# A change to a kernel

A Trainium2 kernel in Tile. Each change is traced through the code before it is run; then its result is given, and at the end why.

## The inputs

From the reference program:

~~~python
D_MODEL = 1024
BATCH = 1
SEQ = 256
DEPTH = 1
PLE_DIM = 256
EPS = 1e-6
FOX_HEADS = 8
FOX_HEAD_DIM = 64
FOX_BLOCK = 128
FOX_WIDTH = FOX_HEADS * FOX_HEAD_DIM
GDN_HEADS = 4
GDN_HEAD_DIM = 128
GDN_CONV = 4
GDN_CHUNK = 64
GDN_WIDTH = GDN_HEADS * GDN_HEAD_DIM
N_GROUPS = 4
EXPERTS_PER_GROUP = 8
N_EXPERTS = N_GROUPS * EXPERTS_PER_GROUP
TOP_K_IN_GROUP = 2
EXPERT_FF = 256
IN_SPLITS = (FOX_WIDTH, FOX_WIDTH, FOX_WIDTH, FOX_HEADS, 3 * GDN_WIDTH, GDN_HEADS, GDN_HEADS, GDN_WIDTH, D_MODEL, D_MODEL)
IN_WIDTH = 3 * FOX_WIDTH + FOX_HEADS + 4 * GDN_WIDTH + 2 * GDN_HEADS + 2 * D_MODEL
kernel_name = 'hybrid_fox_gdn_hmoe_block'
_drawn_inputs = setup_inputs
def setup_inputs(seed: int = 0) -> dict:
    key = jax.random.key(seed)
    ks = jax.random.split(key, 24)
    f32 = jnp.float32
    L = DEPTH
    def nrm(k, shape, fan_in):
        return jax.random.normal(k, shape, f32) * fan_in ** -0.5
    def gain(k, shape):
        return 1.0 + 0.02 * jax.random.normal(k, shape, f32)
    dt = jnp.exp(jax.random.uniform(ks[7], (L, GDN_HEADS), f32, minval=math.log(1e-3), maxval=math.log(1e-1)))
    return {
        'x': jax.random.normal(ks[0], (BATCH, SEQ, D_MODEL), f32),
        'p': jax.random.normal(ks[1], (L, BATCH, SEQ, PLE_DIM), f32),
        'g_mix': gain(ks[2], (L, D_MODEL)),
        'w_in': nrm(ks[3], (L, D_MODEL, IN_WIDTH), D_MODEL),
        'b_forget': jax.random.uniform(ks[4], (L, FOX_HEADS), f32, minval=1.0, maxval=6.0),
        'conv_w': nrm(ks[5], (L, GDN_CONV, 3 * GDN_WIDTH), GDN_CONV),
        'a_log': jnp.log(jax.random.uniform(ks[6], (L, GDN_HEADS), f32, minval=1.0, maxval=16.0)),
        'dt_bias': dt + jnp.log(-jnp.expm1(-dt)),
        'g_onorm': gain(ks[8], (L, GDN_HEAD_DIM)),
        'w_o_fox': nrm(ks[9], (L, FOX_WIDTH, D_MODEL), FOX_WIDTH),
        'w_o_delta': nrm(ks[10], (L, GDN_WIDTH, D_MODEL), GDN_WIDTH),
        'w_out': nrm(ks[11], (L, D_MODEL, D_MODEL), D_MODEL),
        'g_ffn': gain(ks[12], (L, D_MODEL)),
        'w_group': nrm(ks[13], (L, D_MODEL, N_GROUPS), D_MODEL),
        'b_group': 0.01 * jax.random.normal(ks[14], (L, N_GROUPS), f32),
        'w_router': nrm(ks[15], (L, D_MODEL, N_EXPERTS), D_MODEL),
        'b_router': 0.01 * jax.random.normal(ks[16], (L, N_EXPERTS), f32),
        'w_gate': nrm(ks[17], (L, N_EXPERTS, D_MODEL, EXPERT_FF), D_MODEL),
        'w_up': nrm(ks[18], (L, N_EXPERTS, D_MODEL, EXPERT_FF), D_MODEL),
        'w_down': nrm(ks[19], (L, N_EXPERTS, EXPERT_FF, D_MODEL), EXPERT_FF),
        'g_ple': gain(ks[20], (L, D_MODEL)),
        'w_ple_gate': nrm(ks[21], (L, D_MODEL, D_MODEL), D_MODEL),
        'w_ple_proj': nrm(ks[22], (L, PLE_DIM, D_MODEL), PLE_DIM),
        'g_final': gain(ks[23], (D_MODEL,)),
    }
def setup_inputs(seed=0):
    import zlib
    import numpy as np
    out = dict(_drawn_inputs(seed))
    spreads = {}
    factors = {'g_onorm': 4.485,
     'b_group': 15.056,
     'b_router': 3.624,
     'g_ple': 61.006,
     'g_final': 8.428,
     'g_ffn': 3.518}
    for name, (base, spread) in spreads.items():
        noise = np.random.default_rng([zlib.crc32(name.encode()), seed]).standard_normal(out[name].shape)
        drawn = base * np.exp(spread * noise) if base else spread * noise
        out[name] = __import__('jax').numpy.asarray(drawn.astype(out[name].dtype))
    for name, factor in factors.items():
        out[name] = (out[name] * factor).astype(out[name].dtype)
    return out
~~~

## The kernel

This version passes the check below. Parts that the changes do not touch are left out, as marked.

~~~python
import concourse.bass as bass
import concourse.tile as tile
from concourse import mybir
import math
from contextlib import ExitStack
F32 = mybir.dt.float32
F32R = mybir.dt.float32r
BF = mybir.dt.bfloat16
I32 = mybir.dt.int32
AF = mybir.ActivationFunctionType
OP = mybir.AluOpType
AX = mybir.AxisListType
# ... lines 13 to 16 left out
T = 256
E = 32
CAP = 64
NSTAY = 7
UNITS = [[0, 1, 2, 3], [4, 5], [6, 7]] + [list(range(e, e + 4)) for e in range(8, E, 4)]
NU = len(UNITS)
WPG = (7, "g")
UE, UL = NU - 2, NU - 1
FEW = 16
# ... lines 26 to 34 left out
def _cols(spec):
    at, n = {}, 0
    for name, w in spec:
        at[name] = (n, n + w)
# ... lines 39 to 45 left out
class Timed:
    def __init__(self, plan, key, eng):
        self.plan, self.key, self.eng = plan, key, eng
# ... lines 49 to 54 left out
    def cost(self, op, a):
# ... lines 56 to 66 left out
        fixed, each = {"S": (0.08, 0.00083), "V": (0.13, 0.00104), "G": (0.15, 0.0025)}[self.key]
# ... lines 68 to 74 left out
        self.at = self.end = 0.0
        self.told, self.runs = {}, []
        self.scale, self.bias = {}, 0.0
        self.P, self.S, self.V, self.G = (Timed(self, k, e) for k, e in zip("PSVG", (nc.tensor, nc.scalar, nc.vector,
                                                                                      nc.gpsimd)))
# ... lines 80 to 85 left out
    def tell(self, name, at=None):
        self.told.setdefault(name, []).append(self.end if at is None else at)
    def after(self, name, n=1):
        return lambda: 0.0 if n <= 0 else self.told[name][n - 1] if len(self.told.get(name, ())) >= n else None
    def add(self, gen, dense=False):
        r = [self.end, None, gen, dense]
        if dense:
            self.runs.append(r)
        else:
            self.runs.insert(sum(not q[3] for q in self.runs), r)
# ... lines 96 to 114 left out
class Ring:
    def __init__(self, nc, plan, queue):
        self.nc, self.plan, self.queue, self.free, self.here, self.cap = nc, plan, list(queue), [], {}, 0
        self.index, self.pieces, self.more = None, None, {}
    def add(self, pool, tag, first, last, kept=0):
        self.free += [(pool, f"{tag}{i}", self.plan.end) for i in range(first, last)]
        self.cap += last - first - kept
        self.pump()
    def take(self, dtype):
        pool, tag, at = self.free.pop(0)
# ... lines 125 to 128 left out
    def pump(self):
        while self.queue:
# ... lines 131 to 136 left out
            else:
                t, slot, at = self.take(F32)
            i = E + k
            if j is not None:
                a, b = (c * D // 2 for c in j)
                self.rows(t[:, a:b], src, self.pieces[j][:, i - FIRST:i - FIRST + 1])
                at = self.more[name, j] = self.plan.load(at, (b - a) * 512)
                if j[0]:
                    continue
            else:
# ... lines 147 to 154 left out
                at = self.plan.load(at, 1 << 20)
# ... lines 156 to 169 left out
        self.plan, self.ring, self.cap, self.ready, self.held = plan, ring, cap, {}, 0
# ... lines 171 to 214 left out
    def there(self, name, j, part=1):
# ... lines 216 to 221 left out
def hybrid_block(tc, x, p_t, w_in, w_o_fox, w_o_delta, w_out, w_gate, w_up, w_down, w_ple_gate,
                 w_ple_proj, g_final, keep_in, mix_in, out, dbg=None):
    nc = tc.nc
    plan = Plan(nc)
    V, S, P, G = plan.V, plan.S, plan.P, plan.G
    tell, after = plan.tell, plan.after
# ... lines 228 to 233 left out
    keep = outer.enter_context(tc.tile_pool(name="keep", bufs=1))
    ring_a = outer.enter_context(tc.tile_pool(name="ring_a", bufs=1))
    NA, NQ, NB, NS = 8, 4, 5, 3
# ... lines 237 to 287 left out
    ma = mixa.enter_context(tc.tile_pool(name="ma", bufs=1, side="right"))
# ... lines 289 to 296 left out
    def K(name):
        a, b = KEEP[name]
        return kp[:, a:b]
    ident = K("ident")
# ... lines 301 to 403 left out
        G.tensor_tensor(lo, w, hi.bitcast(F32), op=OP.subtract)
# ... lines 405 to 423 left out
    slots = [ring_a.tile([128, 2048], F32, name=f"rq{i}") for i in range(NQ)]
# ... lines 425 to 454 left out
        V.tensor_tensor(e12, e12, a12, op=OP.min)
# ... lines 456 to 460 left out
        V.tensor_scalar(u12, e12, 1.0, None, op0=OP.add)
        V.tensor_scalar(beta, beta, 1.0, None, op0=OP.add)
        V.reciprocal(beta, beta)
        V.tensor_scalar(bh, beta, 0.5, None, op0=OP.mult)
# ... lines 465 to 468 left out
        V.tensor_tensor(v12, v12, u12, op=OP.mult)
        yield
        V.tensor_tensor(l12, l12, v12, op=OP.subtract)
        V.scalar_tensor_tensor(l12, a12, 0.0, l12, op0=OP.max, op1=OP.add)
# ... lines 473 to 496 left out
        V.tensor_scalar(causal, K("before"), -BIG, None, op0=OP.mult)
        yield
        tell("qk", plan.end + 2.0)
        V.tensor_tensor(bw, bw, beta, op=OP.mult)
# ... lines 501 to 504 left out
        P.matmul(ps, hi, aH, start=first, stop=False)
        P.matmul(ps, hi, aL, start=False, stop=False)
        P.matmul(ps, lo, aH, start=False, stop=last)
# ... lines 508 to 529 left out
    def conv_evac(dst, base):
        def f(c, ps):
# ... lines 532 to 540 left out
            th = ma.tile([128, T], F32, name="cvt", bufs=2)
# ... lines 542 to 568 left out
        pt = ps_t("nv")
# ... lines 570 to 581 left out
    def dz_evac(c, ps):
        th = ma.tile([128, T], F32, name="cvt", bufs=2)
        S.activation(th, ps, AF.Tanh, scale=0.5)
# ... lines 585 to 590 left out
    def gdn(c):
# ... lines 592 to 632 left out
        S.activation(dt_, dt_, AF.Exp, scale=-1.0)
        yield from until("conv4", 4)
        pt = transposes(kT[:, :, cs])
# ... lines 636 to 645 left out
        pt = transposes(ym)
# ... lines 647 to 649 left out
        pg = gp()
# ... lines 651 to 671 left out
        V.tensor_tensor(x32, ident32.to_broadcast([128, 4, 32]), b32, op=OP.subtract)
# ... lines 673 to 719 left out
        pc = gp()
# ... lines 721 to 725 left out
        if c == 1:
# ... lines 727 to 730 left out
            wt = dm
# ... lines 732 to 734 left out
        pt = transposes(vT[:, :, cs])
# ... lines 736 to 767 left out
        pt = transposes(qT[:, :, cs])
# ... lines 769 to 780 left out
        V.tensor_tensor(dt_, pi, dt_, op=OP.mult)
# ... lines 782 to 797 left out
        pt = transposes(ot)
# ... lines 799 to 807 left out
    def fox(h2):
# ... lines 809 to 819 left out
        def top(ps):
            m = ma.tile([128, 6], F32, name="fmx", bufs=2)
            V.tensor_reduce(m[:, 0:1], ps[:, 0:128], axis=AX.X, op=OP.max, negate=True)
            V.tensor_reduce(m[:, 1:2], ps[:, 128:384], axis=AX.X, op=OP.max, negate=True)
            return m
        def expo(ps, m):
            p = ma.tile([128, 384], F32, name="fpr", bufs=2)
# ... lines 827 to 833 left out
        def turn(p):
            ps = ps_t("fx")
            for i in range(3):
                P.transpose(ps[:, i * 128:(i + 1) * 128], p[:, i * 128:(i + 1) * 128], ident)
            return ps
        def back(ps):
            t = ma.tile([128, 384], F32, name="fpt", bufs=2)
# ... lines 841 to 853 left out
        a = turn(pa)
# ... lines 855 to 857 left out
        b = turn(pb)
# ... lines 859 to 861 left out
        py = ps_t("fx")
        for j in range(2):
            for o in range(2):
                h = 2 * h2 + o
                v = fv[:, j, h * 64:(h + 1) * 64]
                ro = slice(o * 64, (o + 1) * 64)
                p = (ta, tb)[o]
                if j == 0:
                    P.matmul(py[ro, 0:256], v, p[:, 0:256], start=True, stop=False, skip_group_check=True)
                else:
                    P.matmul(py[ro, 128:256], v, p[:, 256:384], start=False, stop=True, skip_group_check=True)
# ... lines 873 to 878 left out
    def more():
# ... lines 880 to 882 left out
        yield after("slots", 2)
# ... lines 884 to 888 left out
    def o_proj(name, aH, aL, evac):
        for i in range(2):
            for j in range(2):
                for c in range(2):
# ... lines 893 to 895 left out
                    cc = slice(c * 128, (c + 1) * 128)
# ... lines 897 to 920 left out
    plan.HOP = 0.6
# ... lines 922 to 929 left out
    mr = outer.enter_context(tc.tile_pool(name="mr", bufs=1, side="right"))
# ... lines 931 to 935 left out
    psp = pps.enter_context(tc.tile_pool(name="psp2", bufs=1, space=PSUM))
    acc = [[ps_t(f"sum{t}{n}") for n in range(2)] for t in range(2)]
    BUFS.update(mm=2)
    count.update(mm=0, pm=0)
    plan.told.pop("mm")
    def fuse_delta(c, ps):
# ... lines 942 to 947 left out
        S.activation(mH, m, AF.Copy, scale=0.5)
        yield
        V.scalar_tensor_tensor(mL, m, 0.5, mH.bitcast(F32), op0=OP.mult, op1=OP.subtract)
        merged.append((mH, mL))
# ... lines 952 to 956 left out
    wrt = K("w_rt").rearrange("p (k c) -> p k c", k=8)
    h2T = tf.rearrange("p h t -> p (h t)").rearrange("p (t k q) -> p t k q", t=2, k=8)
    def out_proj():
        for k, ts in [(k, (0, 1)) for k in range(5)] + [(k, (t,)) for t in range(2) for k in range(5, 8)]:
# ... lines 961 to 964 left out
            for t in ts:
                tt = slice(t * 128, (t + 1) * 128)
# ... lines 967 to 984 left out
    def residual(t):
        for n in range(2):
            yield after(f"acc{t}", n + 1)
            s = slice(n * 512, (n + 1) * 512)
# ... lines 989 to 992 left out
        if t == 0:
            G.tensor_copy(xH[:, 0], parted(0))
# ... lines 995 to 1001 left out
    def lows(t, h):
        k = slice(4 * h, 4 * h + 4)
        V.tensor_tensor(xL[:, t, k], parted(t)[:, k], xH[:, t, k].bitcast(F32), op=OP.subtract)
    def squares(t, n):
        S.activation(dzs[:, 2 * n:2 * n + 2, :].rearrange("p k q -> p (k q)"), xt[:, t, n * 512:(n + 1) * 512],
                     AF.Square, scale=1.0 / 32, accum_out=st2[:, t, n:n + 1])
# ... lines 1008 to 1013 left out
    gr = keep.tile([128, 2, E, 2], F32, name="gr")
    before, first = K("before"), K("first")
# ... lines 1016 to 1026 left out
    def turned(t, n):
        pt = ps_t("mm")
        for kk in range(4):
            P.transpose(pt[:, kk * 128:(kk + 1) * 128], xt[:, t, (4 * n + kk) * 128:(4 * n + kk + 1) * 128], ident)
# ... lines 1031 to 1035 left out
    def last_tile():
# ... lines 1037 to 1050 left out
        for i in range(2):
            m = 128 // len(UNITS[i])
            for o, e in enumerate(UNITS[i]):
                S.activation(d[:, 128 * i + o * m:128 * i + (o + 1) * m], K("slots")[:, 0:m], AF.Square, scale=-1.0,
                             bias=rk[:, 0, e:e + 1])
        S.activation(g0[:, 0].rearrange("p a s -> p (a s)"), d, AF.Relu, scale=-1.0, bias=ones[:, 0:1])
# ... lines 1057 to 1061 left out
            gather(0, k)
        yield from route(1)
        rank(1)
        lows(1, 0)
        for k in range(4, 8):
            gather(0, k)
        places(1)
        yield
# ... lines 1070 to 1076 stand in the diff
    def gather(t, k):
        if t == 0 and k % 2 == 0:
            xb.append(ps_t(f"sum{k // 4}{k // 2 % 2}"))
        for part in (xH, xL):
            P.matmul(xb[k // 2][:, k % 2 * 256:k % 2 * 256 + 256], part[:, t, k, :], g0[:, t].rearrange("p a s -> p (a s)"),
                     start=t == 0 and k % 2 == 0 and part is xH,
                     stop=t == 1 and part is xL, skip_group_check=True)
    def route(t):
        yield after(f"rstd{t}")
        V.scalar_tensor_tensor(lg[:, t, :], pl[t][:, 0:36], st2[:, t, 3:4], K("b_rt"), op0=OP.mult, op1=OP.add)
        g, m, e = g4[:, t], sc[:, t], el[:, t]
        V.tensor_reduce(m[:, 0:1], lg[:, t, 0:4], axis=AX.X, op=OP.max)
        yield
        V.scalar_tensor_tensor(g, lg[:, t, 0:4], m[:, 0:1], K("lead"), op0=OP.is_ge, op1=OP.mult)
        V.tensor_reduce(m[:, 1:2], g, axis=AX.X, op=OP.max)
# ... lines 1092 to 1114 left out
    plan.add(out_proj(), dense=True)
    for t in range(2):
        plan.add(residual(t))
    plan.add(ffn_norm(0))
    plan.add(last_tile())
    G.tensor_tensor(wrt, wrt, K("g_rt")[:, :, None].to_broadcast([128, 8, 36]), op=OP.mult)
    plan.HOP = 0.15
    plan.run()
    dump("x2", xt.rearrange("p t d -> p (t d)"))
    dump("lg", lg.rearrange("p t c -> p (t c)"))
    mixb.close()
# ... lines 1126 to 1132 stand in the diff
    def turn():
        count["ga"] += 1
        return after("ga", count["ga"] - 1)
    total = [[None, None], [None, None]]
    def add_x2():
# ... lines 1138 to 1143 stand in the diff
                            xL[:, t].bitcast(F32).rearrange("p k q -> p q k"), op=OP.add)
            yield
        tell("x2in")
    def weights():
        yield after("X0", 8)
        V.tensor_scalar(sc[:, :, 0:1], m8[:, :, 0:1], -1.0, None, op0=OP.mult)
        V.tensor_reduce(sc[:, :, 1:2], lg[:, :, 0:4], axis=AX.X, op=OP.max, negate=True)
        yield
# ... lines 1152 to 1155 left out
        V.tensor_tensor(tmp, tmp, sel, op=OP.mult)
        V.tensor_reduce(sc[:, :, 3:4], tmp, axis=AX.X, op=OP.add)
# ... lines 1158 to 1162 left out
        V.tensor_tensor(gr[:, :, :, 1], tmp, sc[:, :, 4:5].to_broadcast([128, 2, E]), op=OP.mult)
        V.tensor_scalar(gr[:, :, :, 0], r.to_broadcast([128, 2, E]), 0.5, None, op0=OP.mult)
        tell("weights")
        yield
    so = mo.tile([32, 36], F32, name="so")
    perm = mo.tile([32, E], F32, name="perm")
    rkp = K("before")[:, 0:2 * E].rearrange("p (t e) -> p t e", t=2)
    grp = mo.tile([128, 2, E, 2], F32, name="grp")
# ... lines 1171 to 1173 left out
    idx = mo.tile([128, E], I32, name="idx")
    late = E - FIRST
    late_slots = K("before")[:, 2 * E:2 * E + 32]
    idp = {j: mo.tile([128, late], I32, name=f"idp{j[0]}{j[1]}") for j in dict.fromkeys(PIECES + HALVES)}
    rowf = mo.tile([128, late], F32, name="rowf")
    def order_experts():
        yield after("sel", 2)
        pt = ps_t("dn")
# ... lines 1182 to 1186 left out
        keys, key, at = so[:, 0:32], so[:, 32:33], so[:, 33:34]
        V.scalar_tensor_tensor(key, pt[0:32, 32:33], 64.0, K("base")[0:32, 32:33], op0=OP.mult, op1=OP.add)
        V.scalar_tensor_tensor(keys, pt[0:32, 0:32], 64.0, K("base")[0:32, 0:32], op0=OP.mult, op1=OP.add)
        V.tensor_scalar(keys, keys, key, None, op0=OP.is_gt)
        V.tensor_reduce(at, keys, axis=AX.X, op=OP.add)
        V.tensor_scalar(perm, K("places")[0:32, 0:32], at, None, op0=OP.is_equal)
        yield
        pt = ps_t("dn")
        P.matmul(pt[:, 0:32], K("places")[0:32, 32:33].to_broadcast([32, 128]), perm, start=True, stop=True)
        yield
        V.tensor_scalar(idx, pt[:, 0:32], K("places")[:, 33:34], None, op0=OP.add)
        tell("idx")
        V.tensor_scalar(rowf, pt[:, E - late:E], K("places")[:, 33:34], None, op0=OP.add)
# ... lines 1200 to 1203 left out
        yield from permute(rk, rkp, K("w_rt")[0:32, 0:256])
        tell("rkp")
# ... lines 1206 to 1208 left out
        r = mo.tile([128, 2, 128], F32, name="hidT").rearrange("p k s -> p (k s)")[0:32]
        yield from permute(gr[:, :, :, 1], grp[:, :, :, 1], r)
        V.tensor_copy(grp[:, :, :, 0], gr[:, :, :, 0])
        tell("grp")
        x = so[:, 0:1]
        V.tensor_scalar(x, at, -5.5, None, op0=OP.add)
        V.tensor_tensor(x, x, x, op=OP.mult)
        V.tensor_scalar(so[:, 34:35], x, 4.0, 32.0, op0=OP.is_lt, op1=OP.mult)
        V.tensor_scalar(so[:, 35:36], at, UNITS[UE][0] - 0.5, float(FEW - 32), op0=OP.is_gt, op1=OP.mult)
        V.tensor_tensor(so[:, 34:35], so[:, 34:35], so[:, 35:36], op=OP.add)
        yield
        pt = ps_t("sum00")
        P.matmul(pt[:, 0:32], so[:, 34:35].to_broadcast([32, 128]), ident[0:32, 0:32], start=True, stop=True)
# ... lines 1222 to 1224 left out
        V.tensor_reduce(big[:, 0:1], rko.rearrange("p t e -> p (t e)"), axis=AX.X, op=OP.max)
        yield
        pt = ps_t("sum00")
        P.transpose(pt[0:1, 0:128], big[:, 0:1], ident)
        yield
        V.tensor_reduce(big[0:1, 1:2], pt[0:1, 0:128], axis=AX.X, op=OP.max)
# ... lines 1231 to 1233 left out
    def permute(src, dst, r):
        pt = ps_t("sum01")
        for t in range(2):
            P.transpose(pt[0:32, t * 128:(t + 1) * 128], src[:, t], ident)
        yield
        S.copy(r, pt[0:32, 0:256])
        yield
        for t in range(2):
            P.matmul(pt[:, 256 + t * 32:288 + t * 32], r[:, t * 128:(t + 1) * 128], perm, start=True, stop=True)
        yield
        V.tensor_copy(dst, pt[:, 256:320].rearrange("p (t e) -> p t e", t=2))
# ... lines 1245 to 1265 stand in the diff
            elif i:
                one_hot(g[:, t], ranks[:, t], UNITS[2 * i] + UNITS[2 * i + 1])
            else:
                for u in us:
                    one_hot(g[:, t, u:u + 1], ranks[:, t], UNITS[u])
        if i == 0:
            lows(1, 1)
# ... lines 1273 to 1279 stand in the diff
                    yield turn()
                    pt = ps_t("ga")
# ... lines 1282 to 1293 stand in the diff
                    plan.add(features_of(i, (k - 1, k), X, xb[k // 2]))
                if k < 7:
                    continue
            yield
# ... lines 1298 to 1312 stand in the diff
        yield
    def features_of(i, ks, X, pt):
        pt = pt.rearrange("p (k a s) -> p k a s", k=len(ks), s=128)
        for kk, k in enumerate(ks):
            S.activation(X[:, :, k], pt[:, kk], AF.Copy, scale=K("g_ffn")[:, k:k + 1])
            tell(f"X{i}")
        if i:
            tell("ga")
        yield
# ... lines 1322 to 1328 stand in the diff
                names = [f"{nm}{e}" for e in u]
                yield ring.there(*names)
                yield after("hd", i * j)
                yield after("zl", 2 * (i - 1 - UE))
                w = [ring.get(n).rearrange("p (k f) -> p k f", k=8) for n in names]
# ... lines 1334 to 1342 stand in the diff
                if j == 0:
                    tell("gate")
                    plan.add(silu(i, pg[0]))
            tell("gu")
# ... lines 1347 to 1372 stand in the diff
        tell("ga")
        PR[i] = c
        tell("rows")
        yield
# ... lines 1377 to 1383 stand in the diff
        g = K("w_rt")[:, 0:256].rearrange("p (t c) -> p t c", t=2)
        for t in range(2):
            V.tensor_tensor(g[:, t].rearrange("p (a o s) -> p a o s", a=2, o=4),
                            K("slots")[:, None, None, 0:FEW].to_broadcast([128, 2, 4, FEW]),
                            rkp[:, t, None, UNITS[i][0]:UNITS[i][-1] + 1, None].to_broadcast([128, 2, 4, FEW]), op=OP.is_equal)
        yield
        yield turn()
        pc = ps_t("ga")[:, 0:256]
        for t in range(2):
# ... lines 1393 to 1399 stand in the diff
        yield
    using = []
    def hidden(i, pg):
        u = UNITS[i]
        m = 128 // len(u)
        yield after("rows", i + 1)
        yield after("th", i + 1)
        yield after("hT", i)
        yield after("rkp")
# ... lines 1409 to 1415 stand in the diff
        pt = ps_t("ga")[:, 0:256]
        for k in range(2):
            P.transpose(pt[:, k * 128:(k + 1) * 128], hd.rearrange("p (q k) -> p k q", k=2)[:, k], ident)
        using.pop()
        yield
        yield after("grp")
        hT = mo.tile([128, 2, 128], F32, name="hidT")
        S.copy(hT.rearrange("p k s -> p (k s)"), pt)
# ... lines 1424 to 1433 left out
        for n in range(2):
            if u[0] >= FIRST:
                yield ring.arrived(HALVES[n], *names)
            if i < UE:
                yield after("y", 2 * i + n)
                py = ps_t("dn")
            else:
                yield after("zl", 2 * (i - UE))
                yield (turn() if n else after("y", 2 * i))
                py = ps_t(("dn", "ga")[n])
            for k in range(2):
                for o in range(len(u)):
                    P.matmul(py[o * m:(o + 1) * m, :].rearrange("p (q d) -> p q d", q=2), hT[:, k, o * m:(o + 1) * m],
                             w[o][:, 2 * n:2 * n + 2, k, :], start=k == 0, stop=k == 1, skip_group_check=True)
            plan.add((parts if i < UE else late_parts)(i, n, py))
# ... lines 1449 to 1451 left out
    def parts(i, n, py):
        yield after("cb", 2 * (2 * i + n))
        if i == 0:
            yield after("flag")
            for t in range(2):
                total[t][n] = ps_t(f"sum{t}{n}")
        yH, yL = (mo.tile([128, 512], F32R, name=a) for a in ("yH", "yL"))
        S.copy(yH, py)
        yield
        V.tensor_tensor(yL, py, yH.bitcast(F32), op=OP.subtract)
        tell("y")
        yield
        for t in range(2):
            for y in (yH, yL):
                P.matmul(total[t][n], PR[i][:, t * 128:(t + 1) * 128], y, start=i == 0 and y is yH, stop=i == UE - 1 and y is yL)
            tell("cb")
            if i == UE - 1:
                tell(f"done{t}")
        yield
    def overflow():
        (flat, s1, _), (parts_, s2, _) = ring.take(F32), ring.take(F32R)
        def part(a, n):
            return flat[:, a:a + n]
        X = part(0, 512).rearrange("p (k s) -> p k s", k=8)
        w, tt_, rg, hT = part(512, 512), part(1024, 512), part(1536, 6).rearrange("p (t c) -> p t c", t=2), part(1664, 128)
        wt, oh, prod = part(1792, 2), part(1800, 64).rearrange("p (t e) -> p t e", t=2), part(1864, 64).rearrange("p (t e) -> p t e", t=2)
        g, c, yH, yL = parts_[:, 0:128], parts_[:, 256:512], parts_[:, 512:768], parts_[:, 768:1024]
        n = nc.values_load(flag[0:1, 0:1], min_val=0, max_val=1)
        with tc.If(n > 0):
            V.memset(big[:, 0:1], 1.0)
            V.tensor_copy(rg[:, :, 1:2], gr[:, :, 0, 0:1])
            with tc.For_i(0, E) as e:
# ... lines 1484 to 1486 left out
                for i, src in ((0, rko), (2, gr[:, :, :, 1])):
                    V.tensor_tensor(prod, src, oh, op=OP.mult)
                    V.tensor_reduce(rg[:, :, i:i + 1], prod, axis=AX.X, op=OP.add)
                with tc.For_i(0, T // 64):
                    for t in range(2):
                        V.tensor_scalar(g[:, t * 64:(t + 1) * 64], K("slots"), rg[:, t, 0:1], None, op0=OP.is_equal)
                    V.tensor_scalar(rg[:, :, 0:1], rg[:, :, 0:1], -64.0, None, op0=OP.add)
                    for k in range(8):
# ... lines 1495 to 1500 left out
                        S.activation(X[:, k, :], pt[:, 0:64], AF.Copy, scale=K("g_ffn")[:, k:k + 1])
                    pc = ps_t("ga")
                    for t in range(2):
                        P.transpose(pc[0:64, t * 128:(t + 1) * 128], g[:, t * 64:(t + 1) * 64].bitcast(F32), ident)
                    S.copy(c[0:64], pc[0:64, 0:T])
# ... lines 1506 to 1508 left out
                    V.tensor_copy(wt[0:64], pt[0:64, 0:2])
                    pt = ps_t("ga")
                    pg = [pt[:, 0:256], pt[:, 256:512]]
                    for j, ww in enumerate((w_gate, w_up)):
                        for kc in range(4):
# ... lines 1514 to 1516 left out
                            for k in range(2):
                                P.matmul(pg[j][0:64], X[:, 2 * kc + k, :], wv[:, k, :], start=kc == 0 and k == 0,
                                         stop=kc == 3 and k == 1)
                    th, hd = tt_[0:64, 0:256], tt_[0:64, 256:512]
                    S.activation(th, pg[0][0:64], AF.Tanh, scale=wt[0:64, 0:1])
                    V.scalar_tensor_tensor(th, th, 1.0, pg[0][0:64], op0=OP.add, op1=OP.mult)
                    V.scalar_tensor_tensor(hd, th, wt[0:64, 1:2], pg[1][0:64], op0=OP.mult, op1=OP.mult)
                    pt = ps_t("ga")
                    for k in range(2):
                        P.transpose(pt[:, k * 64:(k + 1) * 64], hd.rearrange("p (q k) -> p k q", k=2)[:, k], ident[0:64, 0:64])
                    S.copy(hT, pt[:, 0:128])
                    for n_ in range(4):
# ... lines 1529 to 1536 left out
                        for t in range(2):
                            for y in (yH, yL):
                                P.matmul(total[t][n_ // 2][:, (n_ % 2) * 256:(n_ % 2 + 1) * 256],
                                         c[0:64, t * 128:(t + 1) * 128], y[0:64], start=False, stop=False, skip_group_check=True)
        return s1, s2
    def crowded():
# ... lines 1543 to 1546 left out
        yield turn()
        ring.cap += 2
        was = dict(plan.free)
        slots = overflow()
        plan.free.update({key: max(was[k] for k in "PSVG") + 4.0 for key in "PSVG"})
        plan.free["D"], plan.end = was["D"], plan.free["P"]
        for slot in slots:
# ... lines 1554 to 1557 left out
    st = mo.tile([128, 2, 12], F32, name="stp")
    ple = []
    def ple_rows():
        yield after("gu", 4)
        ring.cap -= 3
        for _ in range(3):
            yield lambda: ring.free[0][2] if ring.free else None
            ple.append(ring.take(F32)[0])
        pT = ple[1][:, 0:512].rearrange("p (k t) -> p k t", k=2)
        nc.sync.dma_start(pT, p_t.rearrange("(k p) t -> p k t", p=128))
        at = plan.load(plan.end, 1 << 18)
        yield after("group", 3)
        yield ring.there("wpp0")
        yield lambda: at
        wp = ring.get("wpp0").rearrange("p (k c) -> p k c", k=2)
        for t in range(2):
            for n in range(2):
                yield turn()
# ... lines 1576 to 1579 left out
                S.activation(ple[0][:, t * D + n * 512:t * D + (n + 1) * 512], ps, AF.Copy, scale=0.5)
# ... lines 1581 to 1584 left out
    def scaled():
        for k in range(4):
            yield ring.there(f"wpg{k}")
            w = ring.get(f"wpg{k}")
            for j in range(2):
                s, g = slice(j * 1024, (j + 1) * 1024), K("g_ple")[:, 2 * k + j:2 * k + j + 1]
                if j:
                    V.tensor_scalar(w[:, s], w[:, s], g, None, op0=OP.mult)
                else:
                    S.activation(w[:, s], w[:, s], AF.Copy, scale=g)
                tell("wg")
                yield
    def wg(k, n):
        return ring.get(f"wpg{k // 2}")[:, k % 2 * 1024 + n * 512:k % 2 * 1024 + (n + 1) * 512]
# ... lines 1599 to 1605 stand in the diff
    features = []
    def feat(t):
        return features[0][:, t % 2]
    def few(a, k0, k1):
        return a[:, k0:k1, 0:4 * FEW].rearrange("p k (o s) -> p k o s", s=FEW)
    def some(a):
        return a.rearrange("p (k o s) -> p k o s", o=4, s=32)[:, :, :, 0:FEW]
    def x3(t):
        return ple[2][:, t * D:(t + 1) * D]
    def early_features(t):
        yield lambda: 0.0 if len(ple) > 2 and features else None
        for n in range(2):
# ... lines 1618 to 1621 left out
            yield turn()
            pt = ps_t("ga")
            for kk in range(4):
                P.transpose(pt[:, kk * 128:(kk + 1) * 128], x[:, kk * 128:(kk + 1) * 128], ident)
# ... lines 1626 to 1630 left out
    def z_early():
        yield after("gate", UE + 1)
        for t, n, h in ((0, 0, 0), (1, 0, 0), (0, 0, 1), (0, 1, 0), (0, 1, 1), (1, 0, 1), (1, 1, 0), (1, 1, 1)):
            yield after(f"a{t}", max(n, h) + 1)
            if h == 0:
                PR["z", t, n] = ps_t(f"sum{t}{n}")
            for k in range(4 * h, 4 * h + 4):
                yield after("wg", k + 1)
                P.matmul(PR["z", t, n], feat(t)[:, k, :], wg(k, n), start=k == 0, stop=False)
# ... lines 1640 to 1642 left out
    def product(z, a, k, n):
        for j in range(2):
            P.matmul(z[64 * j:64 * j + 64], a[:, k + j, 0:64], wg(k + j, n), start=k == 0, stop=k == 6, skip_group_check=True)
    def late_parts(i, n, py):
        yield after("yT", 2 * (i - UE))
        yield after("lp", 4 * (i - UE))
# ... lines 1649 to 1655 left out
        yield after("zearly", min(i - UE + 1, 2))
        yield after("zl", 2 * (i - UE - 1))
        yield turn()
        pt = ps_t("ga")
        for kk in range(4):
            P.transpose(pt[:, kk * 128:(kk + 1) * 128], y[:, kk * 128:(kk + 1) * 128], ident)
        yield
        S.copy(few(feat(i - UE), 4 * n, 4 * n + 4), some(pt))
# ... lines 1664 to 1666 left out
    def spread(i, j, src):
        yield after("cb", 4 * UE)
        yield after("lp", 4 * (i - UE) + j)
        yH, yL = (mo.tile([128, 512], F32R, name=a) for a in ("yH", "yL"))
        PR["late"] = yH, yL
        S.copy(yH, src)
        yield
        V.tensor_tensor(yL, src, yH.bitcast(F32), op=OP.subtract)
    def late_spread(i, n, y):
        yield from spread(i, n, y)
        yH, yL = PR["late"]
        yield
        for t in range(2):
            yield turn()
            ps = ps_t("ga")
            for part in (yH, yL):
                P.matmul(ps, PR[i][:, t * 128:(t + 1) * 128], part, start=part is yH, stop=part is yL)
# ... lines 1684 to 1688 left out
        V.tensor_tensor(x, x, ps, op=OP.add)
# ... lines 1690 to 1692 left out
    def z_late(i):
        for n in range(2):
            yield after("yT", 2 * (i - UE) + 1)
            yield after("th" if n else "y", i + 2 if n else 2 * i + 1)
            z = ps_t(("dn", "gate")[n])
            for k in range(0, 8, 2):
                yield after("yT", 2 * (i - UE) + k // 4 + 1)
                product(z, feat(i - UE), k, n)
            plan.add(z_spread(i, n, z))
    def z_spread(i, n, z):
        yield from spread(i, 2 + n, z)
        zH, zL = PR["late"]
        tell("zl")
        yield after("C2", i - UE + 1)
        yield after("hT", NU if i == UL - 1 and n else 0)
        for t in range(2):
            for part in (zH, zL):
                P.matmul(PR["z", t, n], PR["C2", i][:, t * 128:(t + 1) * 128], part, start=False, stop=False)
        tell("lp")
        yield
    def last_down(hT, names, w):
        m = 128 // len(names)
        yield lambda: ring.free[0][2] if len(ring.free) > 1 and not ring.queue else None
        PR["ly"], PR["lz"] = ring.take(F32R)[0], ring.take(F32R)[0]
        for j, (a, b) in enumerate(PIECES):
            yield ring.arrived((a, b), *names)
            yield after("zl", 2 * (UL - UE))
            yield after("ldn", j)
            py = ps_t("dn")[:, 0:256 * (b - a)]
            for k in range(2):
                for o in range(len(names)):
                    P.matmul(py[o * m:(o + 1) * m, :].rearrange("p (q d) -> p q d", q=b - a), hT[:, k, o * m:(o + 1) * m],
                             w[o][:, a:b, k, :], start=k == 0, stop=k == 1, skip_group_check=True)
            plan.add(last_y(j, py))
            yield
    def last_y(j, py):
        a, b = PIECES[j]
        n = 256 * (b - a)
        yH, yL = (PR["ly"][:, i * 1024 + 256 * a:i * 1024 + 256 * b] for i in range(2))
        S.copy(yH, py)
        yield
        V.tensor_tensor(yL, py, yH.bitcast(F32), op=OP.subtract)
# ... lines 1735 to 1738 left out
    def last_turned(j, yH, yL):
        a, b = PIECES[j]
        yield turn()
        ps = ps_t("ga")[:, 0:128 * (b - a)]
        for k in range(2 * (b - a)):
            for y in (yH, yL):
                P.matmul(ps[:, k * 64:(k + 1) * 64], y[:, k * 128:(k + 1) * 128], some(identr)[:, 0], start=y is yH, stop=y is yL,
                         skip_group_check=True)
        yield
        S.copy(feat(UL - UE)[:, 2 * a:2 * b, 0:64], ps.rearrange("p (k s) -> p k s", s=64))
# ... lines 1749 to 1751 left out
    def last_x3(j, yH, yL):
# ... lines 1753 to 1755 left out
        for t in range(2):
            if n == 512:
                yield turn()
                ps = ps_t("ga")
            elif t == 0:
# ... lines 1761 to 1763 left out
            for part in (yH, yL):
                P.matmul(pt, PR[UL][:, t * 128:(t + 1) * 128], part, start=part is yH, stop=part is yL, skip_group_check=True)
# ... lines 1766 to 1771 left out
    def last_add(j, x, ps, t):
        V.tensor_tensor(x, x, ps, op=OP.add)
# ... lines 1774 to 1776 left out
        for i in range(2) if t is None else (t,):
            S.activation(ple[1][:, 0:256 * (b - a)], x3(i)[:, 256 * a:256 * b], AF.Square, scale=1.0 / 32,
# ... lines 1779 to 1781 left out
    def norms():
# ... lines 1783 to 1789 left out
        rsqrts([(st[:, t, 4:5], st[:, t, 3:4], f"p{t}") for t in range(2)], mo, 0.5)
# ... lines 1791 to 1793 left out
    def z_last():
        zs = [ps_t(tag) for tag in ("gate", "up")]
        for j, (a, b) in enumerate(PIECES):
            for n in range(2):
                yield after("hd", NU)
                yield after(f"ly{j}")
                for k in range(2 * a, 2 * b, 2):
                    product(zs[n], feat(UL - UE), k, n)
                if b == 4:
                    plan.add(last_z(n, zs[n]))
    def last_z(n, z):
        zH, zL = (PR["lz"][:, i * 1024 + n * 512:i * 1024 + (n + 1) * 512] for i in range(2))
        S.copy(zH, z)
        yield
        V.tensor_tensor(zL, z, zH.bitcast(F32), op=OP.subtract)
        yield
        yield after("C2", NU - UE)
        for t in range(2):
            for part in (zH, zL):
                P.matmul(PR["z", t, n], PR["C2", UL][:, t * 128:(t + 1) * 128], part, start=False, stop=part is zL)
            plan.add(finish(t, n, PR["z", t, n]))
            yield
    ths = XT.rearrange("p a k s -> p (a k s)")
    def finish(t, n, z):
        s = slice(n * 512, (n + 1) * 512)
        th = ths[:, (2 * t + n) * 512:(2 * t + n + 1) * 512]
        x = x3(t)[:, s]
        yield after("norms")
        S.activation(th, z, AF.Tanh, scale=st[:, t, 4:5])
        yield
        V.scalar_tensor_tensor(th, th, 1.0, ple[0][:, t * D + n * 512:t * D + (n + 1) * 512], op0=OP.add, op1=OP.mult)
        yield
        if n:
            V.tensor_tensor(x, x, th, op=OP.add)
        else:
            x = ps_t(("dn", "ga")[t])
            P.matmul(x, ident, x3(t)[:, s], start=True, stop=False)
            P.matmul(x, ident, th, start=False, stop=True)
        yield
        S.activation(ple[1][:, 0:512], x, AF.Square, scale=1.0 / 32, accum_out=st[:, t, 5 + n:6 + n])
        tell(f"last{t}")
        if n == 0:
            V.tensor_tensor(th, x, ple[1][:, 1024:1536], op=OP.mult)
        yield
    def finals(t):
        yield after(f"last{t}", 2)
        V.scalar_tensor_tensor(st[:, t, 7:8], st[:, t, 5:6], EPS, st[:, t, 6:7], op0=OP.add, op1=OP.add)
        yield from rsqrt_steps([(st[:, t, 8:9], st[:, t, 7:8], f"f{t}")], mo)
        yield
        th, x, r = ths[:, 2 * t * 512:(2 * t + 1) * 512], x3(t)[:, 512:1024], st[:, t, 8:9]
        V.scalar_tensor_tensor(x, x, r, ple[1][:, 1536:2048], op0=OP.mult, op1=OP.mult)
        nc.sync.dma_start(out[t * 128:(t + 1) * 128, 512:1024], x)
        yield
# ... lines 1847 to 1853 stand in the diff
    plan.add(weights())
    for i in range(NU):
        plan.add(rows(i))
    for i in range(UE, NU):
        plan.add(rows2(i))
    plan.add(crowded())
    plan.add(room())
    plan.add(scaled())
# ... lines 1862 to 1864 left out
    plan.add(gate_up(), dense=True)
# ... lines 1866 to 1868 left out
    plan.add(chain(z_early(), *[z_late(i) for i in range(UE, UL)], z_last()), dense=True)
    plan.HOP = 0.15
# ... lines 1871 to 1873 left out
def pack(inputs):
# ... lines 1875 to 1887 left out
    w_rt = np.concatenate([a["w_group"][0], a["w_router"][0]], axis=1)
    keep = {
        "ident": (i == j).astype(f), "g_mix": kmajor(a["g_mix"][0]), "before": (j > i).astype(f),
        "g_ffn": a["g_ffn"][0].reshape(128, 8), "g_rt": kmajor(a["g_ffn"][0]), "g_ple": kmajor(a["g_ple"][0]),
        "b_rt": rep(np.concatenate([a["b_group"][0], a["b_router"][0]])),
        "w_rt": w_rt.reshape(8, 128, 36).transpose(1, 0, 2).reshape(128, 288), "slots": rep(np.arange(1, CAP + 1, dtype=f)),
# ... lines 1894 to 1922 left out
def kernel(**inputs):
# ... lines 1924 to 1927 left out
    for name, a in arrays_of(inputs).items():
        arrays[f"in_{name}"] = a
        args.append(nc.dram_tensor(f"in_{name}", a.shape, mybir.dt.from_np(a.dtype), kind="ExternalInput").ap())
# ... lines 1931 to 1935 left out
~~~

## The check

Each version is built for the chip and then run in the instruction-level simulator with its race detector on. The run must end, and the outputs must be finite and agree with the reference within bounds. A version can fail by a data race, a semaphore race, a deadlock, NaN or inf, wrong values, a read of memory that it has not written, or a refusal by the build. The simulator fills memory that was never written with NaN and refuses most reads of bytes that still belong to an earlier tile. Tile gives a tile its slot at its first write; tiles of one tag take their slots in the order in which the code first writes them, while other ready work may be reordered; a deadlock over slots is found when the kernel is built. The race detector takes semaphore waits and drains, with what follows from them, as order. Queue order serves between TensorE's matmuls and transposes, except in the row-tile case below; on another engine it does not order a compute instruction's write after an earlier compute instruction's read, whatever the distance. It also counts as data races, when nothing orders them, two engines on one PSUM bank and 32-partition quadrant, reads included; two matmuls from different row tiles of one tiling mode into one bank and quadrant; and two Pool instructions in which different Q7 cores both read or both write the same 16 partitions, the cores being counted from each operand's start partition. A wait on an engine's compute instruction covers its earlier compute instructions. Most reads of SBUF or PSUM bytes last written under another tensor's name are refused, padding included.

## Change 1, to the kernel above

~~~diff
--- before.py
+++ after.py
@@ -1070,7 +1070,7 @@
     xb = []
     def one_hot(g, ranks, us):
         m = g.shape[1] * 128 // len(us)
-        places_ = late_slots if us[0] >= UNITS[UE][0] else K("slots")
+        places_ = late_slots if us[0] >= UNITS[UE][0] and m > FEW else K("slots")
         V.tensor_tensor(g.rearrange("p a (e s) -> p (a e) s", s=m),
                           places_[:, None, 0:m].to_broadcast([128, len(us), m]),
                           ranks[:, us[0]:us[-1] + 1, None].to_broadcast([128, len(us), m]), op=OP.is_equal)
@@ -1126,7 +1126,12 @@
     mo = outer.enter_context(tc.tile_pool(name="mo", bufs=1))
     XT = mo.tile([128, 3, 8, 128], F32, name="XT")
     def half(i):
-        return (i % 2) ^ (i // 2 % 3 == 1)
+        return 1 if i >= UE else (i % 2) ^ (i // 2 % 3 == 1)
+    LG = UE // 2
+    def group_of(i):
+        return min(i // 2, LG)
+    def scales(i):
+        return QD[group_of(i)][1][:, i - UE + 1 if i >= UE else half(i)]
     ring.add(mo, "rc", 0, 0, -NS)
     count.update(ga=0)
     identr = mo.tile([128, 128], F32R, name="identr")
@@ -1138,6 +1143,7 @@
         S.copy(identr, ident)
         G.memset(late_slots, -1.0)
         G.tensor_copy(late_slots[:, 0:FEW], K("slots")[:, 0:FEW])
+        tell("add_x2")
         yield lambda: 0.0 if len(ple) > 2 else None
         for t in range(2):
             V.tensor_tensor(x3(t).rearrange("p (q k) -> p q k", k=8), xH[:, t].bitcast(F32).rearrange("p k q -> p q k"),
@@ -1245,21 +1251,23 @@
         yield
     QD, PR = {}, {}
     def group(i):
-        us = range(2 * i, min(2 * i + 2, NU))
-        hs = slice(half(2 * i), half(2 * i) + 1) if len(us) == 1 else slice(0, 2)
+        us = range(2 * i, 2 * i + 2)
         yield after("rows", 2 * i - 2)
         yield after("group", i - 1)
         yield after("G", i)
         g = mo.tile([128, 2, 2, 128], F32R, name="G") if i % 2 else g0
         X = XT[:, (slice(0, 2), slice(0, 3, 2), slice(1, 3))[i % 3]]
-        wt = mo.tile([128, 2, 2], F32, name="wt", bufs=2)
+        wt = mo.tile([128, 3, 2], F32, name="wt", bufs=2)
         QD[i] = (g, wt)
         if i:
             yield after("rkp")
         for t in range(2) if i else (1,):
             yield after("rk", t + 1)
             ranks = rkp if i else rk
-            if i in (1, 3) or half(2 * i) or len(us) == 1:
+            if i == LG:
+                one_hot(g[:, t, 0:1], ranks[:, t], UNITS[2 * i])
+                one_hot(g[:, t, 1:2], ranks[:, t], sum(UNITS[UE:], []))
+            elif i == 1 or half(2 * i):
                 for u in us:
                     h = half(u)
                     one_hot(g[:, t, h:h + 1], ranks[:, t], UNITS[u])
@@ -1273,7 +1281,7 @@
         tell("G")
         yield after("group", i)
         yield after("gu", max(0, 2 * i - 1))
-        m, some_k = 128 * len(us), 4 // len(us)
+        m, some_k = 256, 2
         for k in range(8):
             if i:
                 if k % some_k == 0:
@@ -1282,12 +1290,12 @@
                 a, n = k % some_k * m, 0
                 for t in range(2):
                     for part in (xH, xL):
-                        P.matmul(pt[:, a:a + m], part[:, t, k, :], g[:, t, hs].rearrange("p a s -> p (a s)"),
+                        P.matmul(pt[:, a:a + m], part[:, t, k, :], g[:, t].rearrange("p a s -> p (a s)"),
                                  start=n == 0, stop=n == 3)
                         n += 1
                 if k % some_k < some_k - 1:
                     continue
-                plan.add(features_of(i, range(k + 1 - some_k, k + 1), X[:, hs], pt))
+                plan.add(features_of(i, range(k + 1 - some_k, k + 1), X, pt))
             else:
                 gather(1, k)
                 if k % 2:
@@ -1298,15 +1306,23 @@
         yield after("grp" if i else "weights")
         yield turn()
         pt = ps_t("ga")
-        for a in range(2)[hs]:
-            u = UNITS[2 * i + (half(2 * i + a) if len(us) > 1 else 0)]
+        if i == LG:
+            G.memset(wt[:, 1:3], 0.0)
+        for a in range(3 if i == LG else 2):
+            u = UNITS[2 * i + (half(2 * i + a) if i < LG else a)]
             m = 128 // len(u)
+            n, b = (FEW, (a - 1) * 4 * FEW) if i == LG and a else (m, 0)
             for t in range(2):
                 for o, e in enumerate(u):
-                    P.matmul(pt[o * m:(o + 1) * m, 2 * a:2 * a + 2], g[:, t, a, o * m:(o + 1) * m].bitcast(F32), (grp if i else gr)[:, t, e, :],
-                             start=t == 0, stop=t == 1, skip_group_check=True)
-        yield
-        V.tensor_copy(wt[:, hs].rearrange("p a b -> p (a b)"), pt[:, 2 * hs.start:2 * hs.stop])
+                    P.matmul(pt[o * m:o * m + n, 2 * a:2 * a + 2], g[:, t, min(a, 1), b + o * n:b + (o + 1) * n].bitcast(F32),
+                             (grp if i else gr)[:, t, e, :], start=t == 0, stop=t == 1, skip_group_check=True)
+        yield
+        if i == LG:
+            V.tensor_copy(wt[:, 0], pt[:, 0:2])
+            for o in range(4):
+                V.tensor_copy(wt[32 * o:32 * o + FEW, 1:3].rearrange("p a b -> p (a b)"), pt[32 * o:32 * o + FEW, 2:6])
+        else:
+            V.tensor_copy(wt[:, 0:2].rearrange("p a b -> p (a b)"), pt[:, 0:4])
         tell("wt")
         tell("ga")
         tell("group")
@@ -1322,7 +1338,7 @@
     def gate_up():
         for i, u in enumerate(UNITS):
             m = 128 // len(u)
-            X = XT[:, i % 3]
+            X, few_, at = (XT[:, UE % 3], FEW, (i - UE) * 4 * FEW) if i >= UE else (XT[:, i % 3], m, 0)
             yield after("th", i)
             pg = [None, None]
             for j, nm in enumerate("gu"):
@@ -1334,9 +1350,9 @@
                 pg[j] = ps_t(("gate", "up")[j])[:, 0:256]
                 for k in range(8):
                     if k % 4 == 0:
-                        yield after(f"X{i // 2}", k + 4)
+                        yield after(f"X{group_of(i)}", k + 4)
                     for o in range(len(u)):
-                        P.matmul(pg[j][o * m:(o + 1) * m], X[:, k, o * m:(o + 1) * m], w[o][:, k, :],
+                        P.matmul(pg[j][o * m:o * m + few_], X[:, k, at + o * few_:at + (o + 1) * few_], w[o][:, k, :],
                                  start=k == 0, stop=k == 7, skip_group_check=True)
                 for n in names:
                     ring.done(n)
@@ -1347,26 +1363,39 @@
             plan.add(hidden(i, pg[1]))
             yield
     def silu(i, pg):
-        yield after("wt", i // 2 + 1)
-        wt = QD[i // 2][1]
+        yield after("wt", group_of(i) + 1)
         th = mo.tile([128, 256], F32, name="th")
-        S.activation(th, pg, AF.Tanh, scale=wt[:, half(i), 0:1])
+        S.activation(th, pg, AF.Tanh, scale=scales(i)[:, 0:1])
         yield
         V.scalar_tensor_tensor(th, th, 1.0, pg, op0=OP.add, op1=OP.mult)
         PR[i, "th"] = th
         tell("th")
         yield
     def rows(i):
-        yield after("G", i // 2 + 1)
+        yield after("G", group_of(i) + 1)
         yield after("rows", i)
         yield after("cb", 4 * min(i - 1, UE))
         yield after("lp", 4 * (i - 1 - UE))
         yield after("gate", 1)
-        g = QD[i // 2][0].bitcast(F32)
-        yield turn()
+        if i >= UE:
+            yield after("add_x2")
+            yield lambda: None if using else 0.0
+            using.append(i)
+            g = K("w_rt")[:, 0:256].rearrange("p (t a s) -> p t a s", t=2, a=1)
+            for t in range(2):
+                one_hot(g[:, t], rkp[:, t], UNITS[i])
+            yield
+            yield turn()
+            g = [g[:, t, 0] for t in range(2)]
+        else:
+            g = QD[i // 2][0].bitcast(F32)
+            yield turn()
+            g = [g[:, t, half(i)] for t in range(2)]
         pc = ps_t("ga")[:, 0:256]
         for t in range(2):
-            P.transpose(pc[:, t * 128:(t + 1) * 128], g[:, t, half(i)], ident)
+            P.transpose(pc[:, t * 128:(t + 1) * 128], g[t], ident)
+        if i >= UE:
+            using.pop()
         yield
         c = mo.tile([128, T], F32R, name="C", bufs=2)
         S.copy(c, pc)
@@ -1377,7 +1406,7 @@
     def rows2(i):
         yield after("crowd")
         yield after("rows", i + 1)
-        yield after("wt", UE // 2 + 1)
+        yield after("wt", LG + 1)
         yield after("lp", 4 * max(0, i - UE - 1))
         yield lambda: None if using else 0.0
         using.append(i)
@@ -1393,7 +1422,7 @@
             P.transpose(pc[:, t * 128:(t + 1) * 128], g[:, t], ident)
         using.pop()
         yield
-        PR["C2", i] = QD[UE // 2][0].rearrange("p t a s -> p (t a s)")[:, i % 2 * 256:i % 2 * 256 + 256]
+        PR["C2", i] = QD[LG][0].rearrange("p t a s -> p (t a s)")[:, i % 2 * 256:i % 2 * 256 + 256]
         S.copy(PR["C2", i], pc)
         tell("ga")
         tell("C2")
@@ -1409,7 +1438,7 @@
         yield lambda: None if using else 0.0
         using.append(i)
         hd = K("w_rt")[:, 0:256]
-        V.scalar_tensor_tensor(hd, PR.pop((i, "th")), QD[i // 2][1][:, half(i), 1:2], pg, op0=OP.mult, op1=OP.mult)
+        V.scalar_tensor_tensor(hd, PR.pop((i, "th")), scales(i)[:, 1:2], pg, op0=OP.mult, op1=OP.mult)
         tell("hd")
         yield
         yield turn()
@@ -1599,7 +1628,7 @@
     def room():
         yield after("crowd")
         yield after("x2in")
-        yield after("group", (NU + 1) // 2)
+        yield after("group", LG + 1)
         features.append(mr.tile([128, 2, 8, 128], F32, name="xx0"))
         ring.add(mr, "xx", 1, 2)
         yield
@@ -1847,7 +1876,7 @@
         S.activation(th, th, AF.Copy, scale=r)
         nc.sync.dma_start(out[t * 128:(t + 1) * 128, 0:512], th)
         yield
-    for i in range((NU + 1) // 2):
+    for i in range(LG + 1):
         plan.add(group(i))
     plan.add(add_x2())
     plan.add(order_experts())
~~~

### Trace

1. Hunks, with NU = 9, UE = 7, UL = 8, UNITS[7] = 24..27, UNITS[8] = 28..31, FEW = 16, LG = 3.
- `one_hot`: takes `late_slots` only when m > 16.
- `half`, `group_of`, `scales`: units 7 and 8 map to group 3, `wt` columns 1 and 2.
- `add_x2`: new `tell("add_x2")`.
- `group`: `us` is always two units, `wt` is [128,3,2], group 3 gets a one-hot over experts 24..31, m = 256 and some_k = 2.
- `group` tail: `G.memset(wt[:, 1:3])`, 16-partition matmuls into a "ga" bank, five copies.
- `gate_up`: late units write 16 of each 32 partitions of "gate" and "up".
- `silu`, `hidden`: scale taken from `scales(i)`.
- `rows`: late units build their one-hot in `K("w_rt")[:, 0:256]`.
- `rows2`, `room`, group loop: the constant becomes LG, groups 0..3 only.

2. `half`: 0→0, 1→1, 2→1, 3→0, 4→0, 5→1, 6→0, 7→1, 8→1. Group 3 half 0 holds unit 6: `g[:, t, 0:1]` gives m = 32, and `us[0]` = 20 < 24 selects `K("slots")`. Half 1 gets 8 experts, m = 128 // 8 = 16, so `m > FEW` is false and `K("slots")[0:16]` is used. The shape is [128, 8, 16], with ranks 24:32. Column (e−24)·16+s holds slot s+1 of expert e. Group 2 has `half(4)` = 0 and takes the joint branch with 8 experts, m = 32, as before. Group 4 is gone, and with it the `after("rows", 6)`, "G" and "group" waits that only guarded its own rewrite of `g0` and XT.

3. XT slots. Group 3 uses `slice(0, 2)`: half 0 → XT[0], half 1 → XT[1]. `gate_up` reads unit 6 from XT[6 % 3 = 0] and units 7 and 8 from XT[7 % 3 = 1], with `at` = 0 and 64. Reads run over 0..63 and 64..127, which matches step 2. Are XT[0] and XT[1] free? Their earlier readers are units 3 and 4, and group 3 waits `after("gu", 5)`, units 0..4. `X3` is told 8 times, which meets k + 4 = 8.

4. Weight matmuls for group 3. With a = 0, u = UNITS[6], n = 32 and b = 0, columns 0:2 are written on all 128 partitions. With a = 1, u = UNITS[7] and b = 0. With a = 2, u = UNITS[8] and b = 64, and `min(a, 1)` picks half 1. Outputs are `pt[32o:32o+16, 2a:2a+2]`, starting at 0, 32, 64 and 96. Per a the order is t = 0 with start in each quadrant, then t = 1. The Trainium skill, PSUM — Partial Sum Buffer, says a start clears the written-bits of the bank on the quadrants written and leaves data alone. Each a finishes before the next starts, so columns 0:2 and 2:4 keep their sums. K is 128 throughout, so there is one row tile.

5. Copies. `wt[:, 0]` comes from `pt[:, 0:2]`, fully written. `pt[32o:32o+16, 2:6]` is exactly what a = 1 and a = 2 wrote. Each copy has one input, and starts are on quadrant boundaries. The memset is on SBUF, legal for GpSimd, and precedes the overlapping vector writes in program order, a write-after-write that Tile tracks. Rows 16..31 of each quadrant hold 0. For groups 0..2, `wt[:, 2]` is unwritten, and `scales` reads only `half(i)` ≤ 1 there.

6. `gate_up`, i = 7. `pg[j] = ps_t(("gate", "up")[j])[:, 0:256]` is taken once per unit. Then `P.matmul(pg[j][o * m:o * m + few_], ...)` with m = 32 and few_ = 16 writes partitions 0..15, 32..47, 64..79 and 96..111 only. Before the change all 128 were written. The readers are not narrowed: `S.activation(th, pg, AF.Tanh, scale=...)`, `V.scalar_tensor_tensor(th, th, 1.0, pg, ...)` and the `hd` line all read `pg` on 128 partitions. Who writes partitions 16..31 under this tile? No printed line does. The last writer is unit 6's matmul, into the tile of the previous trip.

7. Is that previous tile the same tile? The body of `ps_t` is left out. The printed uses treat it as an allocator. `count.update(ga=0)` and `turn()` ration the "ga" tag. `total[t][n] = ps_t(f"sum{t}{n}")` and `PR["z", t, n] = ps_t(...)` store the result so that accumulation continues in one tile. `BUFS.update(mm=2)` sets a slot count per tag, and a new pool `psp2` is opened. All of this points to a new pool tile per call. On that reading the Tanh for unit 7 reads 64 partitions × 256 columns that still belong to unit 6's "gate" tile, and the check refuses a read of bytes that belong to an earlier tile. The zero scale makes the arithmetic harmless (tanh(0) = 0, and `hd` = th·0·pg = 0 on finite leftovers). It does not make the read owned. Other partial PSUM writes in the kernel, such as `pg[j][0:64]` in `overflow` and `pt[0:32, ...]` in `permute`, are read back only on the written partitions.

8. `rows` for i ≥ 7. `one_hot(g[:, t], ...)` gets shape [128,1,128] with 4 experts, so m = 32 > 16 and `us[0]` ≥ 24 select `late_slots`. It is written by the GpSimd memset and copy ahead of `tell("add_x2")`, which `rows` awaits. Columns 16..31 hold −1, as in the old group 3 and 4 path, so C keeps its layout of 32 rows per expert. The region is fp32, so the transpose with `ident` needs no bitcast.

9. Sharing of `K("w_rt")[:, 0:256]`. `using.append(i)` comes before the write and `using.pop()` after the transposes are issued, so `hidden` and `rows2` cannot write in between. `permute(rk, rkp, K("w_rt")[0:32, 0:256])` finishes before `tell("rkp")`. Group 3 waits on that before `tell("G")` number 4, which `rows(7)` awaits. Can holding `using` across `turn()` block? `turn()` waits for the previous "ga" tell, and every holder of `using` takes its turn only after acquiring it. A holder of a turn therefore never waits on `using`.

10. Counts. "wt", "group" and "G" are each told 4 times, and the largest waits are LG + 1 = 4. `rows(8)` waits "G" 4. `rows2` overwrites `QD[3][0]` after "wt" 4 and "rows" i + 1 ≥ 8, so `rows(6)` has already read half 0. The `wt` tag has `bufs=2`. Group 3 takes group 1's slot, whose readers are units 2 and 3. The memset is issued after "gu" 5, which follows "th" 4 and "hd" 4 through `after("hd", i * j)`. The tile itself grows by 8 bytes per partition.

11. Weighing. Indices, XT slots, accumulation groups and plan waits close. One fault stands: `silu(7)` reads partitions 16..31 of each quadrant of a "gate" tile that only unit 6's tile wrote. It holds on every schedule if `ps_t` makes a new tile per call, which the printed uses indicate while its body is left out. If it returned one tile, the zeros in `wt` would cancel finite leftovers and the version would pass. The forecast is a refused read of an earlier tile's bytes at the Tanh of unit 7.

Verdict before the run: it reads memory that it has not written, or goes out of bounds (chance of passing: 24 in 100).

### Result

The version read memory that it had not written, or went out of bounds.

~~~text
RuntimeError: Attempt to read data for psum tensor gate_4796 (id: 251) accessed memory that's potentially conflicting with
  - gate_4577 (line 317, 
~~~

## Trying a fix

Steps 6 and 7 found it: gate_4796 is likely the tile of a late unit, and gate_4577, before the message is cut, likely unit 6's. A repair must write all 128 partitions under each late "gate" and "up" tile; clearing both before the matmuls keeps every reader whole.

~~~diff
--- before.py
+++ after.py
@@ -1349,4 +1349,6 @@
                 w = [ring.get(n).rearrange("p (k f) -> p k f", k=8) for n in names]
                 pg[j] = ps_t(("gate", "up")[j])[:, 0:256]
+                if few_ < m:
+                    V.memset(pg[j], 0.0)
                 for k in range(8):
                     if k % 4 == 0:
~~~

The memset owns partitions 16 to 31 of each quadrant in both tiles, and the starting matmuls overwrite the other 16. Zeros also keep th and hd finite. Tile orders the memset after the earlier tile's readers, already traced through the "th" and "hd" waits, and before the matmuls. The extra vector work may shift the plan, and a fault behind the first read, in the 16-partition weights or the late rows, may still appear; those paths look closed. Chance of passing: 83 in 100.

The patched version passed the check.

The pass confirms that owned rows in the late tiles remove the refused read; it was not run on a chip. It cures the fault by defining those rows, and each late tile's matmuls now wait for a vector memset. The "must write all 128 partitions" before the run is too strong: the readers could be narrowed instead, for example with the other rows of `hd`, which the transposes read, cleared (not run). The "up" memset was not tested alone.

## Why change 1 failed

The rule is the check's, as its description gives it: most reads of bytes last written under another tensor's name are refused. Before the change `o * m:(o + 1) * m` covered every partition, so `silu` and `hidden` read only their own tile.

Likely only the checker objects: the Trainium skill, PSUM — Partial Sum Buffer, states that unwritten bytes keep their old data, here finite sums that the zero scale cancels (not run).

The trace in hindsight. The forecast was right. Steps 6 and 7 decided it, and they hold. Step 7 rested on the left-out body of `ps_t`; the two names in the message show that separate calls make separate tiles. The patched version keeps the lines of steps 2, 4, 5 and 8 to 10, and the check accepts them there. Step 6 also named the "up" tile read in `hidden`, which the same memset line covers.

To carry over. When a change narrows the partitions that a matmul writes into a freshly taken PSUM tile, check every reader of that tile for the range it reads. A zero scale on the unwritten rows does not make the read acceptable to the check.
